# A change to a kernel

A Trainium2 kernel in Tile. Each change is traced through the code before it is run; then its result is given, and at the end why.

## The inputs

From the reference program:

~~~python
D_MODEL = 1024
BATCH = 1
SEQ = 256
DEPTH = 1
N_HEADS_A = 8
HEAD_DIM = 64
WIDTH_A = N_HEADS_A * HEAD_DIM
IDX_HEADS = 8
IDX_DIM = 64
TOPK_MAX = 256
N_HEADS_B = 8
WIDTH_B = N_HEADS_B * HEAD_DIM
N_BUCKETS = 32
MAX_DISTANCE = 128
PEER_HEADS = 8
N_KEYS = 128
N_EXPERTS = N_KEYS * N_KEYS
PEER_QDIM = 256
PEER_HALF = PEER_QDIM // 2
PEER_TOPK = 16
Q_BLOCK = 128
TOK_CHUNK = 128
EPS = 1e-6
IN_SPLIT_SIZES = (WIDTH_A, WIDTH_A, WIDTH_A,
                  IDX_HEADS * IDX_DIM, IDX_DIM, IDX_HEADS,
                  WIDTH_B, WIDTH_B, WIDTH_B,
                  D_MODEL, D_MODEL)
IN_WIDTH = 3 * WIDTH_A + IDX_HEADS * IDX_DIM + IDX_DIM + IDX_HEADS + 3 * WIDTH_B + 2 * D_MODEL
MEM_LEN = 256
CONV_CH = D_MODEL // 4
MOBA_WIDTH = D_MODEL // 2
N_MOBA_HEADS = MOBA_WIDTH // HEAD_DIM
GLA_WIDTH = D_MODEL // 4
N_GLA_HEADS = 4
GLA_DV = GLA_WIDTH // N_GLA_HEADS
GLA_DK = GLA_DV // 2
GLA_KEY_WIDTH = N_GLA_HEADS * GLA_DK
GLA_GATE_RANK = 16
GLA_CHUNK = 64
def setup_inputs(seed=0):
    out = dict(first_inputs(seed))
    for name, value in second_inputs(seed + 1).items():
        if name != "x":
            out[name + "_2"] = value
    return out
def setup_inputs(seed=0):
    import zlib
    import numpy as np
    out = dict(_drawn_inputs(seed))
    spreads = {}
    factors = {'b_ada': 3.869,
     'norm1_g': 3.13,
     'norm2_g': 2.907,
     'sc_conv_b_2': 6.102,
     'gla_b_gate_2': 8.0,
     'gla_norm_g_2': 4.015,
     'norm_xattn_g_2': 8.0,
     'norm_mem_g_2': 7.302,
     'ffn_conv_b_2': 23.552,
     'norm_ffn_g_2': 8.0}
    for name, (base, spread) in spreads.items():
        noise = np.random.default_rng([zlib.crc32(name.encode()), seed]).standard_normal(out[name].shape)
        drawn = base * np.exp(spread * noise) if base else spread * noise
        out[name] = __import__('jax').numpy.asarray(drawn.astype(out[name].dtype))
    for name, factor in factors.items():
        out[name] = (out[name] * factor).astype(out[name].dtype)
    return out
~~~

## The kernel

This version passes the check below. Parts that the changes do not touch are left out, as marked.

~~~python
import math
from contextlib import ExitStack
import numpy as np
import concourse.bass as bass
import concourse.tile as tile
from concourse import mybir
FT = mybir.dt.float32
FR = mybir.dt.float32r
BF = mybir.dt.bfloat16
U32 = mybir.dt.uint32
AF = mybir.ActivationFunctionType
OP = mybir.AluOpType
AX = mybir.AxisListType
PSUM = bass.MemoryType.PSUM
DRAM = bass.MemoryType.DRAM
T = 256
D = 1024
KT = 8
EPS = 1e-6
NEG = -3.0e38
TAKEN = -3.4e38
STICKS = "01ggg0gg1g20gg1g3g2g3gg2gg3"
SPLIT = 4
FIRST = 2
N_PRE = (33, 37, 40)
ROUTE_PER = (1, 1, 2)
class Scratch:
    def __init__(self, flat):
        self.flat, self.at, self.names = flat, 0, {}
    def tile(self, shape, dtype, name=None, tag=None, bufs=1):
        key = (name, tuple(shape))
        views = self.names.setdefault(key, [])
        if len(views) < bufs:
            n = int(np.prod(shape[1:]))
            v = self.flat[:shape[0], self.at:self.at + n]
            self.at += n
            assert self.at <= self.flat.shape[1]
            if len(shape) == 3:
                v = v.rearrange("p (a b) -> p a b", b=shape[2])
            elif len(shape) == 4:
                v = v.rearrange("p (a b c) -> p a b c", b=shape[2], c=shape[3])
            views.append(v if dtype == FT else v.bitcast(dtype))
        else:
            views.append(views.pop(0))
        return views[-1]
class Turns:
    def __init__(self, scratch, turns):
        self.scratch, self.turns = scratch, turns
    def tile(self, shape, dtype, name=None, tag=None, bufs=None):
        return self.scratch.tile(shape, dtype, name="w_" + name, bufs=bufs or self.turns)
class Net:
    def __init__(self, ctx, tc, ap, dbg=None):
        self.ctx = ctx
        self.tc, self.nc, self.ap, self.dbg = tc, tc.nc, ap, dbg or (lambda *a: None)
        self.const = ctx.enter_context(tc.tile_pool(name="const", bufs=1))
        self.raw = ctx.enter_context(tc.tile_pool(name="raw", bufs=4))
        self.split_p = ctx.enter_context(tc.tile_pool(name="split", bufs=3))
        self.psp = ctx.enter_context(tc.tile_pool(name="ps", bufs=2, space=PSUM))
        self.hnp = ctx.enter_context(tc.tile_pool(name="hnp", bufs=1, side="right"))
        self.dram = ctx.enter_context(tc.tile_pool(name="dram", bufs=1, space=DRAM))
    def ps(self, shape, tag="mm"):
        return self.psp.tile(shape, FT, name="ps_" + tag, tag=tag, bufs={"acc": 4, "mm": 2, "sm": 2}[tag])
    def weights(self, src, eng="v", hl=None, behind=None):
        nc = self.nc
        raw = self.raw.tile([128, 1024], FT, name="wraw")
        nc.sync.dma_start(raw, src)
        h, l = hl or [self.split_p.tile([128, 1024], FR, name=n) for n in ("wh", "wl")]
        nc.scalar.activation(h, raw, AF.Copy)
        with self.tc.issue_after(behind.ins) if behind else ExitStack():
            (nc.vector if eng == "v" else nc.gpsimd).tensor_tensor(l, raw, h.bitcast(FT), op=OP.subtract)
        return h, l
    def hi_lo(self, name):
        return [self.hnp.tile([128, KT, T], FR, name=f"{name}{i}", tag=f"hn{i}") for i in range(2)]
# ... lines 74 to 87 left out
    def split_scaled(self, h, l, src, g):
        nc = self.nc
        nc.scalar.activation(h, src, AF.Copy, scale=g)
        self.last_low = nc.vector.scalar_tensor_tensor(l, src, g, h.bitcast(FT), op0=OP.mult, op1=OP.subtract)
    def mm3(self, out, a, b, first, last, **kw):
        mm = self.nc.tensor.matmul
        mm(out, a[0], b[0], start=first, stop=False, **kw)
        mm(out, a[0], b[1], start=False, stop=False, **kw)
        self.last_mm = mm(out, a[1], b[0], start=False, stop=last, **kw)
    def fm_block(self, w, x, kts=KT, off=0, out=None):
        ps = self.ps([128, T]) if out is None else out
        for k in range(kts):
            o = off + k * 128
            self.mm3(ps, (w[0][:, o:o + 128], w[1][:, o:o + 128]), (x[0][:, k, :], x[1][:, k, :]),
                     k == 0, k == kts - 1)
        return ps
    def tm_block(self, src, x, ncol, engs, consume):
        per = 1024 // ncol
        ps = [self.ps([128, ncol], "acc") for _ in range(2)]
# ... lines 107 to 115 left out
        for tb in range(2):
            consume(tb, ps[tb])
    def exp_ln_table(self, after):
        with self.tc.issue_after(after.ins):
            i = self.nc.scalar.add_instruction(mybir.InstLoadActFuncSet(
                act_func_set_id=6, name=self.nc.get_next_instruction_name(), engine=mybir.EngineType.Activation))
        return i.ins
    def rsqrt(self, pool, out, ms, shape):
        nc = self.nc
        r = pool.tile(shape, FT, name="rs_r")
        with self.tc.issue_after(self.table):
            nc.scalar.activation(r, ms, AF.Ln)
            self.last_exp = nc.scalar.activation(r, r, AF.Exp, scale=-0.5)
        t = pool.tile(shape, FT, name="rs_t")
        nc.vector.tensor_mul(t, r, r)
        nc.vector.tensor_mul(t, t, ms)
        nc.vector.tensor_scalar(t, t, -0.5, 1.5, op0=OP.mult, op1=OP.add)
        nc.vector.tensor_mul(out, r, t)
    def squares(self, pool, tot, x, j, eng=None):
        nc = self.nc
        sq = pool.tile([128, T], FT, name="sq", bufs=4 if eng else 2) if j else tot
        nc.scalar.activation(sq, x[:, j], AF.Square)
        if j:
            (eng or nc.vector).tensor_tensor(tot, tot, sq, op=OP.add)
    def square_sum(self, tot):
        ps = self.ps([128, 2], "sm")
        for tb in range(2):
            self.last_sum = self.nc.tensor.matmul(ps[:, tb:tb + 1], tot[:, tb * 128:tb * 128 + 128],
                                                  self.ones[:, :1], start=True, stop=True)
        return ps
    def rstd(self, pool, ps):
        ms = pool.tile([128, 2], FT, name="ms")
        self.nc.vector.tensor_scalar(ms, ps, 1.0 / D, EPS, op0=OP.mult, op1=OP.add)
        r = pool.tile([128, 2], FT, name="rcol")
        self.rsqrt(pool, r, ms, [128, 2])
        return r
    def spread(self, pool, rc, name):
        nc = self.nc
        r = pool.tile([128, T], FT, name=name)
        dg = pool.tile([128, 2, 128], FT, name="diag")
        ps = self.ps([128, 2, 128], "sm")
        for tb in range(2):
            nc.vector.tensor_scalar(dg[:, tb], self.ident, rc[:, tb:tb + 1], None, op0=OP.mult)
            self.last_sum = nc.tensor.matmul(ps[:, tb], self.ones, dg[:, tb], start=True, stop=True)
        nc.scalar.activation(r, ps.rearrange("p a b -> p (a b)"), AF.Copy)
        return r
    def all_squares(self, pool, x, name):
        tot = pool.tile([128, T], FT, name=name)
        for j in range(KT):
            self.squares(pool, tot, x, j)
        return tot
    def constants(self):
        nc, c = self.nc, self.const
        self.relx = c.tile([128, 256], FT, name="relx")
        nc.gpsimd.iota(self.relx, pattern=[[1, 256]], base=-128, channel_multiplier=-1,
                       allow_small_or_imprecise_dtypes=True)
        diag = self.relx[:, 128:256]
        self.ident = c.tile([128, 128], FT, name="ident")
        nc.vector.tensor_scalar(self.ident, diag, 0.0, None, op0=OP.is_equal)
        self.ones = c.tile([128, 128], FT, name="ones")
        nc.vector.memset(self.ones, 1.0)
        self.io128 = c.tile([128, 128], FT, name="io128")
        nc.gpsimd.iota(self.io128, pattern=[[1, 128]], base=0, channel_multiplier=0,
                       allow_small_or_imprecise_dtypes=True)
        self.vecs = c.tile([128, 7, 8], FT, name="vecs")
        self.b_ada = c.tile([128, 48], FT, name="b_ada")
        self.mod = c.tile([128, 48], FT, name="mod")
        self.gs = c.tile([128, 2, 8], FT, name="gs")
    def load_cond(self, pool):
        nc = self.nc
        row = pool.tile([1, D], FT, name="crow")
        nc.sync.dma_start(row, self.ap["c"])
        nc.scalar.dma_start(self.vecs, self.ap["vecs"])
        nc.scalar.dma_start(self.b_ada, self.ap["b_ada"])
        self.cond = pool.tile([128, D], FT, name="cond")
        for z in range(2):
            cs = slice(512 * z, 512 * z + 512)
            ps = self.ps([128, 512], "mm")
            nc.tensor.matmul(ps, self.ones[0:1, :], row[:, cs], start=True, stop=True)
            self.last_act = nc.scalar.activation(self.cond[:, cs], ps, AF.Silu)
        self.condd = self.dram.tile([1, D], FT, name="condd")
        nc.scalar.dma_start(self.condd, self.cond[0:1, :])
    def ada_one(self, pool, j, w=None):
        nc = self.nc
        if w is None:
            w = self.raw.tile([128, D], FT, name="wraw")
        nc.sync.dma_start(w, self.ap["w_ada"][j])
        junk = pool.tile([128, D], FT, name="junk")
        return nc.vector.scalar_tensor_tensor(junk, w, 1.0, self.cond, op0=OP.mult, op1=OP.mult,
                                              accum_out=self.mod[:, j:j + 1])
    def ada_end(self, j0, j1):
        self.nc.vector.tensor_add(self.mod[:, j0:j1], self.mod[:, j0:j1], self.b_ada[:, j0:j1])
    def adaln(self, pool, y, r):
        nc = self.nc
        hl = self.hi_lo("hn2")
        for k in range(KT):
            z = pool.tile([128, T], FT, name="hn", tag="yt", bufs=2)
            nc.vector.tensor_mul(z, y[:, k], r)
            shift = self.mod[:, 24 + k:25 + k]
            nc.scalar.activation(hl[0][:, k], z, AF.Identity, bias=shift)
            nc.vector.scalar_tensor_tensor(hl[1][:, k], z, shift, hl[0][:, k].bitcast(FT), op0=OP.add, op1=OP.subtract)
        return hl
    def first_mixer(self):
        nc, tc, ap = self.nc, self.tc, self.ap
        with ExitStack() as es:
            x1 = es.enter_context(tc.tile_pool(name="x1", bufs=1, side="right"))
            x = self.x = x1.tile([128, KT, T], FT, name="x")
            P = es.enter_context(tc.tile_pool(name="m1", bufs=1))
            A = es.enter_context(tc.tile_pool(name="m1a", bufs=1))
            self.cm = P.tile([128, 256], FT, name="cm")
            nc.vector.tensor_scalar(self.cm, self.relx, 0.0, NEG, op0=OP.is_gt, op1=OP.mult)
            self.lower = P.tile([128, 128], FT, name="lower")
            nc.vector.tensor_scalar(self.lower, self.relx[:, 128:], 0.0, None, op0=OP.is_lt)
            self.upper = P.tile([128, 128], FT, name="upper")
            nc.vector.tensor_scalar(self.upper, self.relx[:, 128:], 0.0, None, op0=OP.is_gt)
            self.load_cond(A)
            nc.sync.dma_start(x, ap["x"])
            self.table = self.exp_ln_table(self.last_act)
            tot = P.tile([128, KT, T], FT, name="sqs", tag="bias1")
            for k in range(0, KT, 2):
                nc.scalar.activation(tot[:, k:k + 2], x[:, k:k + 2], AF.Square)
                if k:
                    nc.gpsimd.tensor_tensor(tot[:, :2], tot[:, :2], tot[:, k:k + 2], op=OP.add)
            ps = self.ps([128, 2], "sm")
            for i in range(4):
                tb = i % 2
                nc.tensor.matmul(ps[:, tb:tb + 1], tot[:, i // 2, tb * 128:tb * 128 + 128], self.ones[:, :1],
                                 start=i == 0, stop=i > 1, skip_group_check=True)
            hn = self.hi_lo("hn0")
            qi = P.tile([128, 4, T], FT, name="qi", tag="qx")
            accs = [self.ps([128, T], "acc") for _ in range(4)]
            first = []
            def first_block(hl):
                i = len(first)
                first.append([0, self.weights(ap["w_in"][i], "ggvv"[i], hl)])
            def first_products(k):
                for i, e in enumerate(first):
                    w = e[1]
                    for kk in range(e[0], k + 1):
                        o = slice(kk * 128, kk * 128 + 128)
                        self.mm3(accs[i], (w[0][:, o], w[1][:, o]), (hn[0][:, kk], hn[1][:, kk]), kk == 0, kk == KT - 1)
                    e[0] = k + 1
                    if k == KT - 1:
                        self.last_copy = nc.scalar.activation(qi[:, i], accs[i], AF.Copy)
            spare = [P.tile([128, 2, D], FR, name=f"w0{i}", tag=t) for i, t in enumerate(("pT0", "hm1"))]
            more = [P.tile([128, D], FT, name="wada_" + t, tag=t)
                    for t in ("kx", "pT1", "bias0", "ya0", "ya1", "yb0", "yb1", "va", "vb")]
            def ada_pair(k):
                if k < KT:
                    self.ada_one(A, 8 + k, more.pop() if more else None)
                    self.last_ada = self.ada_one(A, k)
            for k in range(3):
                ada_pair(k)
            with tc.issue_after(self.last_ada.ins):
                r = self.spread(P, self.rstd(P, ps), "rstd")
            xr = P.tile([128, KT, T], FT, name="xr", tag="sga")
            for k in range(0, KT, 2):
                nc.gpsimd.tensor_tensor(xr[:, k:k + 2], x[:, k:k + 2], r[:, None, :].to_broadcast([128, 2, T]),
                                        op=OP.mult)
            for k in range(KT):
                ada_pair(k + 3)
                self.ada_end(k, k + 1)
                self.ada_end(8 + k, 9 + k)
                nc.vector.scalar_tensor_tensor(self.gs[:, 0, k:k + 1], self.mod[:, 8 + k:9 + k], 1.0,
                                               self.vecs[:, 0, k:k + 1], op0=OP.add, op1=OP.mult)
                y = P.tile([128, T], FT, name="y1", bufs=2)
                for t in (hn[0][:, k], y):
                    nc.scalar.activation(t, xr[:, k], AF.Identity, scale=self.gs[:, 0, k:k + 1],
                                         bias=self.mod[:, k:k + 1])
                with tc.issue_after(self.last_ada.ins):
                    nc.vector.tensor_tensor(hn[1][:, k], y, hn[0][:, k].bitcast(FT), op=OP.subtract)
                if k in (0, 2, 4, 5):
                    first_block([t[:, len(first)] for t in spare] if len(first) < 2 else None)
                first_products(k)
            W = es.enter_context(tc.tile_pool(name="m1w", bufs=2))
# ... lines 291 to 293 left out
            def behind():
                if todo:
                    self.ada_one(A, todo.pop(0))
            def blk():
                w = self.weights(wsrc[nb[0]], "g")
                nb[0] += 1
                if nb[0] > 17:
                    behind()
                return self.fm_block(w, hn)
            def fm(name, n, scale=1.0):
                t = P.tile([128, n, T], FT, name=name, tag=name[0] + "x")
                for j in range(n):
                    self.last_copy = nc.scalar.activation(t[:, j], blk(), AF.Copy, scale=scale)
                return t
            def tm(name):
                t = P.tile([128, 2, 512], FT, name=name)
                self.tm_block(wsrc[nb[0]:nb[0] + 4], hn, 512, "gg",
                              lambda tb, ps: nc.scalar.activation(t[:, tb], ps, AF.Copy))
                nb[0] += 4
                return t
            qi_last = self.last_copy
            ki = P.tile([128, T], FT, name="ki")
            wiT = P.tile([128, T], FT, name="wiT")
# ... lines 317 to 320 left out
            wi = P.tile([128, 2, 8], FT, name="wi")
            ps = self.ps([128, 2, 8], "sm")
            for tb in range(2):
                nc.tensor.transpose(ps[:, tb], wiT[64:72, tb * 128:tb * 128 + 128], self.ident[64:72, 64:72])
            nc.vector.tensor_copy(wi, ps)
            with tc.issue_after(qi_last.ins):
                bk = P.tile([32, 384], FT, name="bk")
                nc.scalar.dma_start(bk, ap["bucket"])
                rb = P.tile([32, 8], FT, name="rb")
                nc.scalar.dma_start(rb, ap["rel_bias"])
                ps = self.ps([128, 384], "sm")
                nc.tensor.matmul(ps[:8], rb, bk, start=True, stop=True)
                rr = P.tile([8, 384], FT, name="rr")
                nc.vector.tensor_copy(rr, ps[:8])
                line = self.dram.tile([8, 384], FT, name="line")[:, :]
                nc.scalar.dma_start(line, rr)
                rows = self.dram.tile([128, 8 * 384], FT, name="rows")[:, :]
                nc.scalar.dma_start(rows, bass.AP(tensor=line.tensor, offset=line.offset, ap=[[0, 128], [1, 8 * 384]]))
                bias = []
                for tb in range(2):
                    n = 128 * (tb + 1)
                    b = P.tile([128, 8, n], FT, name=f"bias{tb}")
# ... lines 343 to 346 left out
            for tb in range(2):
                n = 128 * (tb + 1)
                cm = self.cm[:, 256 - n:]
                acc = P.tile([128, n], FT, name=f"acc{tb}")
                def add(h0, ps):
                    rel = W.tile([128, 512], FT, name="rel")
                    nh = ps.shape[1]
                    rv = rel[:, :nh * n].rearrange("p (a b) -> p a b", b=n)
                    nc.scalar.activation(rv, ps, AF.Relu)
                    for i in range(nh):
                        h = h0 + 2 * i
                        nc.vector.scalar_tensor_tensor(acc, rv[:, i], wi[:, tb, h:h + 1], cm if h == 0 else acc,
                                                       op0=OP.mult, op1=OP.add)
                self.scores(qi, ki, tb, n, slice(0, 4), add)
                m8 = W.tile([128, 8], FT, name="m8")
# ... lines 362 to 371 left out
            def dsa(tb, lg, hs, ps):
                d = lg[:, hs]
                nc.vector.scalar_tensor_tensor(d, ps, 0.125, d, op0=OP.mult, op1=OP.add)
                nc.vector.tensor_add(d, d, sel[tb][:, None, :].to_broadcast(list(ps.shape)))
                return d
# ... lines 377 to 380 left out
            ya = [P.tile([128, 4, T], FR, name=f"ya{i}") for i in range(2)]
# ... lines 382 to 384 left out
            yb = [P.tile([128, 4, T], FR, name=f"yb{i}") for i in range(2)]
            sg = [P.tile([128, 8, T], FT, name=nm) for nm in ("sga", "sgb")]
# ... lines 387 to 405 left out
            for j2 in range(4):
                wa = self.weights(ap["w_proj"][2 * j2], "g")
                wb = self.weights(ap["w_proj"][2 * j2 + 1])
                for i in range(2):
                    j = 2 * j2 + i
                    pa = self.fm_block(wa, ya, 4, i * 512)
                    m = W.tile([128, T], FT, name="m")
                    nc.vector.tensor_mul(m, pa, sg[0][:, j])
                    pb = self.fm_block(wb, yb, 4, i * 512)
                    m2 = W.tile([128, T], FT, name="m2")
# ... lines 416 to 418 left out
            tot = P.tile([128, T], FT, name="tot")
            gs = self.gs[:, 1]
            nc.vector.scalar_tensor_tensor(gs, self.mod[:, 32:40], 1.0, self.vecs[:, 1], op0=OP.add, op1=OP.mult)
            y2 = P.tile([128, KT, T], FT, name="y2", tag="sga")
# ... lines 423 to 429 left out
            self.xd = self.dram.tile([128, KT, T], FT, name="xd")
# ... lines 431 to 434 left out
    def scores(self, q, k, tb, n, pairs, consume):
        per = min(512 // n, pairs.stop - pairs.start)
        for g in range(pairs.start, pairs.stop, per):
            pss = [self.ps([128, per, n], "acc") for _ in range(2)]
            for i in range(per):
                for p in range(2):
                    s = slice(64 * p, 64 * p + 64)
                    kk = k[s, g + i, :n] if len(k.shape) == 3 else k[s, :n]
                    self.nc.tensor.matmul(pss[p][:, i], q[s, g + i, tb * 128:tb * 128 + 128], kk, start=True, stop=True)
            for p in range(2):
                consume(2 * g + p, pss[p])
    def probs(self, P, q, k, H, causal, lgs, logits, scale=None, ready=None):
        nc = self.nc
        dst = (P.tile([128, H, T], FT, name="pT0"), P.tile([128, H, 128 if causal else T], FT, name="pT1"))
        todo = []
        sts = [P.tile([128, 3, H], FT, name=f"st{tb}") for tb in range(2)]
# ... lines 451 to 477 left out
        for z, (tb, hs) in enumerate(todo):
# ... lines 479 to 481 left out
            t = self.ps([128, sbs, len(hl), 128], "sm" if ready is None or z % 2 == 0 else "mm")
# ... lines 483 to 497 left out
            ps = self.ps([128, T], "sm")
# ... lines 499 to 506 left out
    def stick(self, W, hp, qb, kb, vb, yb):
# ... lines 508 to 516 left out
        az = W.tile([128, 2, 384], FT, name="az")
        lb = W.tile([128, 2, 384], FT, name="lb")
        l1 = W.tile([128, 2, 384], FT, name="l1")
# ... lines 520 to 526 left out
        def diag(t):
            return t.rearrange("q p (a b) -> q p a b", b=128)[:, :, 0::2, :]
# ... lines 529 to 533 left out
            ps = self.ps([128, 384], "sm")
# ... lines 535 to 544 left out
        ps = self.ps([128, T], "sm")
# ... lines 546 to 554 left out
    def peer(self):
        nc, tc, ap = self.nc, self.tc, self.ap
        hn = self.hn2
        P = self.ctx.enter_context(tc.tile_pool(name="p1", bufs=1))
        with ExitStack() as es:
            W = es.enter_context(tc.tile_pool(name="p1w", bufs=2))
            big = P.tile([128, 128, T], FT, name="big")
            flat = big.rearrange("p a b -> p (a b)")
            tail = Scratch(flat[:, 16384:])
            def carve(name, *shape, dtype=FT):
                return tail.tile([128, *shape], dtype, name=name)
# ... lines 566 to 578 left out
            iB = [P.tile([128, T], BF, name=f"iB{c}") for c in range(2)]
            gB = [P.tile([128, T], BF, name=f"gB{z}") for z in range(3)]
            io4 = P.tile([128, 128, 4], BF, name="io4")
# ... lines 582 to 634 left out
            def exps():
                with tc.issue_after(self.last_act.ins):
                    for ie in ies:
                        nc.scalar.activation(ie[:, 2], ie[:, 2], AF.Exp)
            def gates(tb):
                ie = ies[tb]
                g = ie[:, 2].rearrange("p (h k) -> p h k", h=8)
                st = P.tile([128, 8], FT, name="gst")
# ... lines 643 to 645 left out
                ps = self.ps([128, 3, 128], "sm")
# ... lines 647 to 657 left out
            def u_block(e, t, eng):
                ps = self.fm_block(self.weights(ap["peer_u"][e], eng), hn, out=self.ps([128, T], ("mm", "acc", "acc")[e % 3]))
                if t:
                    g = W.tile([128, T], FT, name="gelu", bufs=1)
                    self.last_act = nc.scalar.activation(g[:, :t], ps[:, :t], AF.Gelu)
                    nc.vector.tensor_mul(big[:, e, :t], big[:, e, :t], g[:, :t])
                if t < T:
                    self.last_act = nc.scalar.activation(big[:, e, t:], ps[:, t:], AF.Gelu)
            def route(t, n):
                shape = [128, 2, 128, 4]
                def spread(x, t):
                    x = x[:, t:t + 8].rearrange("p (g t) -> p g t", t=4)
                    return x[:, :, None, :].to_broadcast(shape)
                def onehot(name, a, x, op):
                    o = W.tile(shape, BF, name=name)
                    nc.vector.tensor_tensor(o, a, spread(x, t), op=op)
                    return o
# ... lines 675 to 680 left out
                    ps = self.ps([128, 4, 128], "sm")
# ... lines 682 to 706 left out
            def v_coef(e):
                c = W.tile([128, 2, T], FR, name="c", tag=("oa", "ob0", "ob1")[e % 3])
                self.split(c[:, 0], c[:, 1], big[:, e])
                return c
            def v_part(e, j, c, w):
                self.mm3(acc[j // 2][:, j % 2], (w[0][:, 128 * j:128 * j + 128], w[1][:, 128 * j:128 * j + 128]),
                         (c[:, 0], c[:, 1]), e == 0 and j % 2 == 0, e == 127, skip_group_check=True)
            for e in range(126):
                if e == 64:
                    self.cond = late.tile([128, D], FT, name="cond")
# ... lines 717 to 719 left out
                    x = self.x = late.tile([128, KT, T], FT, name="x")
# ... lines 721 to 723 left out
                if e == 96:
                    self.ada_end(40, 48)
                    g23 = late.tile([128, 2, 8], FT, name="g23")
                    nc.vector.tensor_mul(g23[:, 0], self.vecs[:, 2], self.vecs[:, 3])
                    nc.vector.tensor_mul(g23[:, 1], g23[:, 0], self.mod[:, 40:48])
                    xg = self.xg = late.tile([128, KT, T], FT, name="xg")
# ... lines 730 to 748 left out
    def xg_split(self, pool, x, g, name, tag=None):
        nc = self.nc
        hl = [pool.tile([128, KT, T], FR, name=f"{name}{i}", tag=tag[i] if tag else f"{name}{i}") for i in range(2)]
        for k in range(0, KT, 2):
            y = pool.tile([128, 2, T], FT, name="xgt", tag="yt", bufs=2)
            for i in range(2):
                nc.vector.tensor_scalar(y[:, i], x[:, k + i], self.vecs[:, g, k + i:k + i + 1], None, op0=OP.mult)
            self.split(hl[0][:, k:k + 2], hl[1][:, k:k + 2], y)
        return hl
    def second_mixer(self):
# ... lines 759 to 761 left out
        kv = self.late.tile([128, 4, T], FT, name="memkv")
# ... lines 763 to 765 left out
        P = self.late
        W = Turns(P, 2)
# ... lines 768 to 771 left out
        def load():
            i = nb[0]
            nb[0] += 1
            return self.weights(wsrc[i], "g"), i
        def project(behind=None):
            w, i = load()
            ps = self.ps([128, T], ("mm", "acc", "acc")[i % 3])
            with tc.issue_after(behind.ins) if behind else ExitStack():
                return self.fm_block(w, hl, out=ps)
        for _ in range(4):
            ahead.append(project())
        self.table = self.exp_ln_table(self.last_act)
        t = [P.tile([128, T], FT, name=f"t{i}") for i in range(2)]
        fg2 = P.tile([128, 8], FT, name="fg2")
        nc.vector.tensor_mul(fg2, self.vecs[:, 2], self.vecs[:, 2])
        for j in range(KT):
            sq = W.tile([128, T], FT, name="sq", bufs=3)
# ... lines 789 to 795 left out
        m1 = P.tile([128, 2], FT, name="ms1")
        m2 = P.tile([128, 2], FT, name="ms2")
        rc = P.tile([128, 2], FT, name="rc3")
        rc1 = P.tile([128, 2], FT, name="rc1")
# ... lines 800 to 802 left out
        nc.vector.tensor_scalar(rc1, m1, EPS, None, op0=OP.mult)
# ... lines 804 to 807 left out
        r8 = P.tile([128, 2, T], FT, name="r8")
        nc.vector.tensor_scalar(r8[:, 0], r, 0.125, None, op0=OP.mult)
        nc.vector.tensor_scalar(r8[:, 1], r, 32 ** -0.5, None, op0=OP.mult)
        def blk(dst, rs):
            ps = ahead.pop(0) if ahead else project()
            nc.vector.tensor_mul(dst, ps[:dst.shape[0]], rs[:dst.shape[0]])
        def fm(name, n, rs):
            t = P.tile([128, n, T], FT, name=name)
            for j in range(n):
                blk(t[:, j], rs)
            return t
        def tm(name):
            t = P.tile([128, 2, 512], FT, name=name)
            self.tm_block(wsrc[nb[0]:nb[0] + 4], hl, 512, "gg",
                          lambda tb, ps: nc.scalar.activation(t[:, tb], ps, AF.Identity, scale=rc[:, tb:tb + 1]))
            nb[0] += 4
            return t
        relm = P.tile([128, 256], FT, name="relm")
        nc.vector.tensor_scalar(relm, self.relx, 0.0, -1.0e30, op0=OP.is_gt, op1=OP.mult)
        nc.vector.tensor_add(relm, relm, self.relx)
        Y = es.enter_context(tc.tile_pool(name="m2y", bufs=1))
        y = [Y.tile([128, KT, T], FR, name=f"y2{i}") for i in range(2)]
        lr = P.tile([16, T], FT, name="lr")
# ... lines 831 to 837 left out
        k = P.tile([128, 4, T], FT, name="mk")
# ... lines 839 to 843 left out
        def moba(tb, lg, hs, ps):
            n = lg.shape[2]
            for i, h in enumerate(range(hs.start, hs.stop, 2)):
                nc.vector.scalar_tensor_tensor(lg[:, h], relm[:, 256 - n:], 2.0 ** -(h + 1), ps[:, i],
                                               op0=OP.mult, op1=OP.add)
            return lg[:, hs]
        steps = self.probs(P, q, k, 8, True, [P.tile([128, 8, 128 * (tb + 1)], FT, name=f"mlg{tb}") for tb in range(2)],
# ... lines 851 to 857 left out
        cw = P.tile([128, 2, 4], FT, name="cw")
        nc.scalar.dma_start(cw, ap["sc_conv"])
        V = Turns(Scratch(self.xg.rearrange("p a b -> p (a b)")), 2)
        for j in range(2):
            ub = V.tile([128, T + 2], FT, name="ub")
            cc = V.tile([128, T], FT, name="cc")
# ... lines 864 to 868 left out
            cbt = V.tile([128, T], FT, name="cbt")
# ... lines 870 to 881 left out
    def conv(self, out, ub, w):
        nc = self.nc
        nc.vector.tensor_scalar(out, ub[:, 0:T], w[:, 0:1], w[:, 3:4], op0=OP.mult, op1=OP.add)
        for j in (1, 2):
            nc.vector.scalar_tensor_tensor(out, ub[:, j:j + T], w[:, j:j + 1], out, op0=OP.mult, op1=OP.add)
    def gla(self, P, W, y, lr, gq, gk):
        nc, ap = self.nc, self.ap
        L = Scratch(P.flat[:, :2 * D])
        gw = P.tile([16, 128], FT, name="gw")
        nc.scalar.dma_start(gw, ap["gla_w"])
        gb = P.tile([128, 1], FT, name="gb")
        nc.scalar.dma_start(gb, ap["gla_b"])
        gn = P.tile([128, 64], FT, name="gn")
        nc.scalar.dma_start(gn, bass.AP(tensor=ap["gla_g"].tensor, offset=ap["gla_g"].offset, ap=[[0, 128], [1, 64]]))
        ps = self.ps([128, T], "sm")
        nc.tensor.matmul(ps, gw, lr, start=True, stop=True)
        az = P.tile([128, T], FT, name="gaz")
        b = P.tile([128, T], FT, name="gcum")
        nc.scalar.activation(az, ps, AF.Abs, bias=gb)
        nc.scalar.activation(az, az, AF.Exp, scale=-1.0)
        nc.scalar.activation(az, az, AF.Ln, bias=1.0)
        nc.vector.tensor_scalar(b, ps, gb, 0.0, op0=OP.add, op1=OP.min)
        nc.vector.tensor_sub(az, b, az)
        keep = P.tile([128, T], FT, name="gkeep")
# ... lines 906 to 909 left out
        eb = P.tile([128, T], FT, name="geb")
        qd = P.tile([128, T], FT, name="gqd")
        kd = P.tile([128, T], FT, name="gkd")
        ke = P.tile([128, T], FT, name="gke")
        nc.scalar.activation(eb, b, AF.Exp, scale=i16)
        nc.scalar.activation(kd, b, AF.Exp, scale=-i16)
        bl = P.tile([128, 4], FT, name="gbl")
# ... lines 917 to 924 left out
        ps = self.ps([128, 2, 128], "sm")
        for tb in range(2):
            nc.tensor.transpose(ps[:, tb], ke[:, tb * 128:tb * 128 + 128], self.ident)
        keT = P.tile([128, 2, 128], FT, name="gkeT")
        nc.vector.tensor_copy(keT, ps)
        S = []
        for n in range(3):
            pp = slice(64 * (n % 2), 64 * (n % 2) + 64)
            ps = self.ps([128, T], "sm")
            nc.tensor.matmul(ps, keT[pp, n // 2], gvo[pp, n // 2, :256], start=True, stop=True)
            s = P.tile([128, T], FT, name=f"gS{n}")
# ... lines 936 to 944 left out
        msk = P.tile([128, 64], FT, name="gmask")
        nc.vector.tensor_scalar(msk[:64], self.relx[:64, 128:192], 0.0, None, op0=OP.is_ge)
        nc.vector.tensor_scalar(msk[64:], self.relx[64:, 192:256], 0.0, None, op0=OP.is_ge)
        at = P.tile([128, 2, 4, 64], FT, name="gat")
# ... lines 949 to 959 left out
        po = self.ps([128, 2, 4, 64], "sm")
# ... lines 961 to 972 left out
        sq = L.tile([128, 8, 64], FT, name="gsq")
        pov = po.rearrange("p a h e -> p (a h) e")
        nc.scalar.activation(sq, pov, AF.Square)
        ms = P.tile([128, 8], FT, name="gms")
        nc.vector.tensor_reduce(ms, sq, axis=AX.X, op=OP.add)
        nc.vector.tensor_scalar(ms, ms, 1.0 / 64, EPS, op0=OP.mult, op1=OP.add)
        rs = P.tile([128, 8], FT, name="grs")
        self.rsqrt(P, rs, ms, [128, 8])
        o = L.tile([128, 8, 64], FT, name="go")
        nc.vector.tensor_tensor(o, pov, rs[:, :, None].to_broadcast([128, 8, 64]), op=OP.mult)
        nc.vector.tensor_tensor(o, o, gn[:, None, :].to_broadcast([128, 8, 64]), op=OP.mult)
        sg = L.tile([128, 2, 256], FT, name="gsg")
# ... lines 985 to 992 left out
        ps = self.ps([128, 2, T], "sm")
# ... lines 994 to 998 left out
    def mem_prep(self, P):
        nc, ap = self.nc, self.ap
        mem = P.tile([128, KT, T], FT, name="mem", tag="bias1")
        nc.scalar.dma_start(mem, ap["mem"])
        rc = P.tile([128, 2], FT, name="mrc")
        nc.vector.tensor_copy(rc, self.rstd(P, self.square_sum(self.all_squares(P, mem, "tot"))))
        hl = self.xg_split(P, mem, 5, "hm", ("pT0", "hm1"))
        return hl, self.spread(P, rc, "mrstd"), rc
    def mem_kv(self, P, mem):
        nc, ap = self.nc, self.ap
        hl, r, rc = mem
        k = P.tile([128, 2, T], FT, name="mk0", tag="qx")
        v = P.tile([128, 2, T], FT, name="mv0", tag="kx")
# ... lines 1012 to 1016 left out
        self.kvd = self.dram.tile([2, 128, 2, T], FT, name="kvd")
        nc.scalar.dma_start(self.kvd[0], k)
        nc.scalar.dma_start(self.kvd[1], v)
    def next_norm(self):
        return self.hi_lo("nh"), self.norms.tile([128, T], FT, name="nt")
    def add_norm(self, x, j, ps, g, hl, tot, eng=None):
        nc, N = self.nc, self.norms
        nc.vector.tensor_add(x[:, j], ps, x[:, j])
        self.split_scaled(hl[0][:, j], hl[1][:, j], x[:, j], self.vecs[:, g, j:j + 1])
        self.squares(N, tot, x, j, eng)
    def xattn(self):
        nc, tc, ap = self.nc, self.tc, self.ap
        x = self.x
        P = Scratch(self.late.flat[:, 8208:16384])
        W = Turns(P, 2)
        hl, tot = self.h4
        q = P.tile([128, 2, T], FT, name="xq")
        ws = [self.weights(ap["xq"][j], "g") for j in range(2)]
        nrc = P.tile([128, 2, 2], FT, name="nrc")
        def ready(j):
            with tc.issue_after(self.last_sum.ins) if j else ExitStack():
                ps = self.fm_block(ws[j], hl)
            nc.vector.tensor_copy(q[:, j], ps)
            if j == 0:
                rc = self.rstd(P, self.square_sum(tot))
                nc.vector.tensor_scalar(nrc[:, 0], rc, 0.125, None, op0=OP.mult)
                nc.vector.tensor_scalar(nrc[:, 1], rc, -0.125, None, op0=OP.mult)
        *_, p = self.probs(P, q, self.mk, 4, False, [P.tile([128, 4, T], FT, name=f"xlg{tb}") for tb in range(2)],
                           lambda tb, lg, hs, ps: ps, nrc, ready)
        Y = self.fr = self.ctx.enter_context(tc.tile_pool(name="fr", bufs=3))
        y = [Y.tile([128, 2, T], FR, name=f"xy{i}", bufs=1) for i in range(2)]
# ... lines 1048 to 1055 left out
    def ffn(self):
        nc, tc, ap = self.nc, self.tc, self.ap
        x = self.x
        NB = 22
        P = Scratch(self.late.flat[:, 16384:])
        W = Turns(P, 3)
        Y = self.fr
        hl, tot = self.h5
        cw = P.tile([128, 2 * NB, 4], FT, name="fcw")
        nc.scalar.dma_start(cw, ap["ffn_conv"])
        fg = P.tile([128, D], FT, name="fg")
        nc.scalar.dma_start(fg, bass.AP(tensor=ap["final_g2"].tensor, offset=ap["final_g2"].offset,
                                        ap=[[0, 128], [1, D]]))
        xt = P.tile([128, 2, D], FT, name="xt")
        ubs = []
        for i in range(4):
            ub = P.tile([128, T + 2], FT, name=f"fub{i}")
# ... lines 1073 to 1075 left out
        def product(i, z, tag, behind=None):
            w = self.weights(ap["ffn_up"][2 * i + z], "vg"[z ^ (i < 2)], behind=behind)
            return self.fm_block(w, hl, out=self.ps([128, T], tag))
        def up(i, early=()):
            uc = []
            for z in range(2):
# ... lines 1082 to 1084 left out
                o = W.tile([128, T], FT, name=f"fo{z}")
                self.conv(o, ub, cw[:, 2 * i + z])
                uc.append(o)
            s = W.tile([128, T], FT, name="fs")
            self.last_act = nc.scalar.activation(s, uc[0], AF.Silu)
            nc.vector.tensor_mul(s, s, uc[1])
            c = [Y.tile([128, T], FR, name=f"fc{z}") for z in range(2)]
            self.split(c[0], c[1], s)
            return c
        def down(i, c, w, tb, z):
            K = 64 if i == NB - 1 else 128
            t = slice(tb * 128, tb * 128 + 128)
            cs = slice(512 * z, 512 * z + 512)
            self.mm3(acc[tb][z], (c[0][:K, t], c[1][:K, t]), (w[0][:K, cs], w[1][:K, cs]), i == 0, i == NB - 1)
        def transpose_x(tb):
            for j0 in range(0, 8, 4):
                ps = self.ps([128, 4, 128], "sm")
                for j in range(4):
                    nc.tensor.transpose(ps[:, j], x[:, j0 + j, tb * 128:tb * 128 + 128], self.ident)
                nc.scalar.activation(xt[:, tb, j0 * 128:j0 * 128 + 512], ps.rearrange("p a b -> p (a b)"), AF.Copy)
# ... lines 1105 to 1122 left out
        xf = P.tile([128, 2, D], FT, name="xf")
        for tb in range(2):
            ss = W.tile([128, 4], FT, name="oss")
            for z in range(2):
# ... lines 1127 to 1130 left out
                jk = W.tile([128, 512], FT, name="ojk")
                nc.scalar.activation(jk, xt[:, tb, cs], AF.Square, accum_out=ss[:, z:z + 1])
                nc.gpsimd.tensor_tensor(xf[:, tb, cs], xt[:, tb, cs], fg[:, cs], op=OP.mult)
            nc.vector.tensor_add(ss[:, 2:3], ss[:, 0:1], ss[:, 1:2])
            nc.vector.tensor_scalar(ss[:, 2:3], ss[:, 2:3], 1.0 / D, EPS, op0=OP.mult, op1=OP.add)
            self.rsqrt(W, ss[:, 3:4], ss[:, 2:3], [128, 1])
            for z in range(2):
                cs = slice(512 * z, 512 * z + 512)
                if z:
                    nc.scalar.activation(xf[:, tb, cs], xf[:, tb, cs], AF.Copy, scale=ss[:, 3:4])
                else:
                    nc.vector.tensor_scalar(xf[:, tb, cs], xf[:, tb, cs], ss[:, 3:4], None, op0=OP.mult)
                nc.sync.dma_start(ap["out"][tb * 128:tb * 128 + 128, cs], xf[:, tb, cs])
    def run(self):
        self.constants()
        self.first_mixer()
        self.peer()
        self.second_mixer()
        self.xattn()
        self.ffn()
def _fm(w, cols):
    k = w.shape[0] // 128
    b = w[:, cols].reshape(k, 128, len(cols) // 128, 128)
    return b.transpose(2, 1, 0, 3).reshape(len(cols) // 128, 128, k * 128)
def _tm(w, cols):
    per = 1024 // len(cols)
    b = w[:, cols].reshape(8 // per, per, 128, len(cols))
    return b.transpose(0, 2, 1, 3).reshape(8 // per, 128, 1024)
def _col(v):
    return v.reshape(-1, 128).T
def _bucket():
    n = np.clip(255 - np.arange(384), 0, None)
    nf = np.maximum(n, 1).astype(np.float32)
    large = 16 + (np.log(nf / np.float32(16)) / np.float32(math.log(128 / 16)) * np.float32(16)).astype(np.int32)
    b = np.where(n < 16, n, np.minimum(large, 31))
    return (np.arange(32)[:, None] == b[None, :]).astype(np.float32)
def prepare(inputs):
    i = {k: np.asarray(v) for k, v in inputs.items()}
    ar = np.arange
    o = {}
    o["x"] = i["x"][0].T.reshape(8, 128, 256).transpose(1, 0, 2)
    o["mem"] = i["mem_2"][0].T.reshape(8, 128, 256).transpose(1, 0, 2)
    o["c"] = i["c"]
    o["w_ada"] = i["w_ada"][0].T.reshape(48, 128, 1024)
    o["b_ada"] = _col(i["b_ada"][0])
    o["vecs"] = np.stack([_col(v) for v in (
        i["norm1_g"][0], i["norm2_g"][0], i["final_g"], i["norm_mix_g_2"][0], i["norm_xattn_g_2"][0],
        i["norm_mem_g_2"][0], i["norm_ffn_g_2"][0])], axis=1)
    w = i["w_in"][0]
    kiwi = np.concatenate([ar(2048, 2112), ar(2112, 2120), ar(2048, 2104)])
    o["w_in"] = np.concatenate([
        _fm(w, ar(1536, 2048)), _fm(w, kiwi), _fm(w, ar(0, 512)), _fm(w, ar(512, 1024)), _tm(w, ar(1024, 1536)),
        _fm(w, ar(2120, 2632)), _fm(w, ar(2632, 3144)), _tm(w, ar(3144, 3656)), _fm(w, ar(3656, 5704))])
    o["bucket"] = _bucket()
    o["rel_bias"] = i["rel_bias"]
    pa = _fm(i["w_proj_a"][0], ar(1024)).reshape(4, 2, 128, 512).transpose(0, 2, 1, 3)
    pb = _fm(i["w_proj_b"][0], ar(1024)).reshape(4, 2, 128, 512).transpose(0, 2, 1, 3)
    o["w_proj"] = np.stack([pa, pb], axis=1).reshape(8, 128, 1024)
    o["w_out"] = _fm(i["w_out"][0], ar(1024))
    o["peer_wq"] = _fm(i["peer_wq"][0], ar(2048))
    o["sub_keys"] = i["peer_sub_keys"][0].reshape(16, 128, 128).transpose(2, 0, 1)
    o["peer_u"] = i["peer_u"][0].reshape(128, 128, 8, 128).transpose(1, 3, 2, 0).reshape(128, 128, 1024)
    o["peer_v"] = i["peer_v"][0].reshape(128, 128, 1024).transpose(1, 0, 2)
    w = i["w_in_2"][0]
    lr = np.concatenate([ar(3072, 3088), ar(3072 - 112, 3072)])
    cv = np.concatenate([np.concatenate([ar(256 + 128 * j, 384 + 128 * j), ar(512 + 128 * j, 640 + 128 * j),
                                         ar(128 * j, 128 * j + 128)]) for j in range(2)])
    gvo = ar(768 + 1536 + 256, 768 + 1536 + 256 + 512)
    o["w_in2"] = np.concatenate([
        _fm(w, lr), _fm(w, ar(2304, 2560)), _fm(w, ar(768, 1280)), _tm(w, gvo), _fm(w, ar(1280, 1792)),
        _tm(w, ar(1792, 2304)), _fm(w, cv)])
    o["sc_conv"] = np.concatenate([i["sc_conv_w_2"][0], i["sc_conv_b_2"][0][None]], 0).reshape(4, 2, 128).transpose(2, 1, 0)
    o["gla_w"] = i["gla_w_gate_2"][0]
    o["gla_b"] = i["gla_b_gate_2"][0][:, None]
    o["gla_g"] = i["gla_norm_g_2"]
    o["w_out2"] = _fm(i["w_out_2"][0], ar(1024))
    o["xq"] = _fm(i["xattn_wq_2"][0], ar(256))
    wkv = i["xattn_wkv_2"][0]
    o["xkv"] = np.concatenate([_fm(wkv, ar(256)), _tm(wkv, ar(256, 512))])
    o["xo"] = _fm(i["xattn_wo_2"][0], ar(1024)).reshape(2, 4, 128, 256).transpose(0, 2, 1, 3).reshape(2, 128, 1024)
    a = np.concatenate([ar(2752), ar(2688, 2752)]).reshape(22, 1, 128)
    up = np.concatenate([a, a + 2752], 1).reshape(-1)
    o["ffn_up"] = _fm(i["ffn_w_up_2"][0], up)
    cw = np.concatenate([i["ffn_conv_w_2"][0], i["ffn_conv_b_2"][0][None]], 0)[:, up]
    o["ffn_conv"] = cw.reshape(4, 44, 128).transpose(2, 1, 0)
    o["ffn_down"] = i["ffn_w_down_2"][0][a.reshape(-1)].reshape(22, 128, 1024)
    o["final_g2"] = i["final_norm_g_2"][None]
    return {k: np.ascontiguousarray(v) for k, v in o.items()}
def kernel(**inputs):
    import concourse.bacc as bacc
    from concourse.bass_utils import run_bass_kernel_spmd
    arrays = prepare(inputs)
    nc = bacc.Bacc("TRN2", target_bir_lowering=False, num_devices=1)
    ap = {k: nc.dram_tensor(f"in_{k}_dram", a.shape, mybir.dt.from_np(a.dtype), kind="ExternalInput").ap()
          for k, a in arrays.items()}
    ap["out"] = nc.dram_tensor("out_0_dram", (T, D), FT, kind="ExternalOutput").ap()
    with tile.TileContext(nc) as tc, ExitStack() as ctx:
        Net(ctx, tc, ap).run()
    r = run_bass_kernel_spmd(nc, [{f"in_{k}_dram": a for k, a in arrays.items()}], core_ids=[0])
    return r.results[0]["out_0_dram"].reshape(1, T, D)
~~~

## The check

Each version is built for the chip and then run in the instruction-level simulator with its race detector on. The run must end, and the outputs must be finite and agree with the reference within bounds. A version can fail by a data race, a semaphore race, a deadlock, NaN or inf, wrong values, a read of memory that it has not written, or a refusal by the build. The simulator fills memory that was never written with NaN and refuses most reads of bytes that still belong to an earlier tile. Tile gives a tile its slot at its first write; tiles of one tag take their slots in the order in which the code first writes them, while other ready work may be reordered; a deadlock over slots is found when the kernel is built.

## Change 1, to the kernel above

~~~diff
--- before.py
+++ after.py
@@ -185,14 +185,16 @@
         nc = self.nc
         row = pool.tile([1, D], FT, name="crow")
         nc.sync.dma_start(row, self.ap["c"])
-        nc.scalar.dma_start(self.vecs, self.ap["vecs"])
-        nc.scalar.dma_start(self.b_ada, self.ap["b_ada"])
+        self.col = pool.tile([128, KT], FT, name="ccol")
+        nc.sync.dma_start(self.col, self.ap["c_col"])
         self.cond = pool.tile([128, D], FT, name="cond")
         for z in range(2):
             cs = slice(512 * z, 512 * z + 512)
             ps = self.ps([128, 512], "mm")
             nc.tensor.matmul(ps, self.ones[0:1, :], row[:, cs], start=True, stop=True)
             self.last_act = nc.scalar.activation(self.cond[:, cs], ps, AF.Silu)
+        with self.tc.issue_after(self.last_act.ins):
+            self.last_act = nc.scalar.activation(self.col, self.col, AF.Silu)
         self.condd = self.dram.tile([1, D], FT, name="condd")
         nc.scalar.dma_start(self.condd, self.cond[0:1, :])
     def ada_one(self, pool, j, w=None):
@@ -203,6 +205,13 @@
         junk = pool.tile([128, D], FT, name="junk")
         return nc.vector.scalar_tensor_tensor(junk, w, 1.0, self.cond, op0=OP.mult, op1=OP.mult,
                                               accum_out=self.mod[:, j:j + 1])
+    def ada_col(self, ps, j, w):
+        nc = self.nc
+        if w is None:
+            w = self.raw.tile([128, D], FT, name="wraw")
+        nc.sync.dma_start(w, self.ap["w_ada"][8 + j])
+        for k in range(KT):
+            self.last_mm = nc.tensor.matmul(ps, w[:, k * 128:k * 128 + 128], self.col[:, k:k + 1], start=k == 0, stop=k == KT - 1)
     def ada_end(self, j0, j1):
         self.nc.vector.tensor_add(self.mod[:, j0:j1], self.mod[:, j0:j1], self.b_ada[:, j0:j1])
     def adaln(self, pool, y, r):
@@ -229,18 +238,25 @@
             self.upper = P.tile([128, 128], FT, name="upper")
             nc.vector.tensor_scalar(self.upper, self.relx[:, 128:], 0.0, None, op0=OP.is_gt)
             self.load_cond(A)
-            nc.sync.dma_start(x, ap["x"])
+            sq = P.tile([128, KT, T], FT, name="sqs", tag="bias1")
+            for k in range(0, KT, 2):
+                nc.sync.dma_start(x[:, k:k + 2], ap["x"][:, k:k + 2])
+                nc.scalar.activation(sq[:, k:k + 2], x[:, k:k + 2], AF.Square)
+                if k % 4:
+                    nc.vector.tensor_add(sq[:, k - 2:k], sq[:, k - 2:k], sq[:, k:k + 2])
+            nc.scalar.dma_start(self.vecs, self.ap["vecs"])
+            nc.scalar.dma_start(self.b_ada, self.ap["b_ada"])
             self.table = self.exp_ln_table(self.last_act)
-            tot = P.tile([128, KT, T], FT, name="sqs", tag="bias1")
-            for k in range(0, KT, 2):
-                nc.scalar.activation(tot[:, k:k + 2], x[:, k:k + 2], AF.Square)
-                if k:
-                    nc.gpsimd.tensor_tensor(tot[:, :2], tot[:, :2], tot[:, k:k + 2], op=OP.add)
-            ps = self.ps([128, 2], "sm")
-            for i in range(4):
-                tb = i % 2
-                nc.tensor.matmul(ps[:, tb:tb + 1], tot[:, i // 2, tb * 128:tb * 128 + 128], self.ones[:, :1],
-                                 start=i == 0, stop=i > 1, skip_group_check=True)
+            ps = self.ps([128, T], "sm")
+            for i, k in enumerate((0, 1, 4, 5)):
+                nc.tensor.matmul(ps, self.ones, sq[:, k], start=i == 0, stop=i == 3)
+            r = P.tile([128, T], FT, name="rstd")
+            ms = P.tile([128, T], FT, name="msb")
+            nc.vector.tensor_scalar(ms, ps, 1.0 / D, EPS, op0=OP.mult, op1=OP.add)
+            self.rsqrt(P, r, ms, [128, T])
+            bg = P.tile([128, KT], FT, name="bg")
+            nc.vector.scalar_tensor_tensor(bg, self.b_ada[:, 8:16], 1.0, self.vecs[:, 0], op0=OP.add, op1=OP.mult)
+            ada = [self.ps([128, 4], "sm") for _ in range(2)]
             hn = self.hi_lo("hn0")
             qi = P.tile([128, 4, T], FT, name="qi", tag="qx")
             accs = [self.ps([128, T], "acc") for _ in range(4)]
@@ -262,29 +278,24 @@
                     for t in ("kx", "pT1", "bias0", "ya0", "ya1", "yb0", "yb1", "va", "vb")]
             def ada_pair(k):
                 if k < KT:
-                    self.ada_one(A, 8 + k, more.pop() if more else None)
+                    self.ada_col(ada[k % 2][:, k // 2:k // 2 + 1], k, more.pop() if more else None)
                     self.last_ada = self.ada_one(A, k)
-            for k in range(3):
-                ada_pair(k)
-            with tc.issue_after(self.last_ada.ins):
-                r = self.spread(P, self.rstd(P, ps), "rstd")
             xr = P.tile([128, KT, T], FT, name="xr", tag="sga")
             for k in range(0, KT, 2):
                 nc.gpsimd.tensor_tensor(xr[:, k:k + 2], x[:, k:k + 2], r[:, None, :].to_broadcast([128, 2, T]),
                                         op=OP.mult)
             for k in range(KT):
-                ada_pair(k + 3)
+                ada_pair(k)
                 self.ada_end(k, k + 1)
-                self.ada_end(8 + k, 9 + k)
-                nc.vector.scalar_tensor_tensor(self.gs[:, 0, k:k + 1], self.mod[:, 8 + k:9 + k], 1.0,
-                                               self.vecs[:, 0, k:k + 1], op0=OP.add, op1=OP.mult)
+                nc.vector.scalar_tensor_tensor(self.gs[:, 0, k:k + 1], ada[k % 2][:, k // 2:k // 2 + 1], self.vecs[:, 0, k:k + 1],
+                                               bg[:, k:k + 1], op0=OP.mult, op1=OP.add)
                 y = P.tile([128, T], FT, name="y1", bufs=2)
                 for t in (hn[0][:, k], y):
                     nc.scalar.activation(t, xr[:, k], AF.Identity, scale=self.gs[:, 0, k:k + 1],
                                          bias=self.mod[:, k:k + 1])
-                with tc.issue_after(self.last_ada.ins):
+                if True:
                     nc.vector.tensor_tensor(hn[1][:, k], y, hn[0][:, k].bitcast(FT), op=OP.subtract)
-                if k in (0, 2, 4, 5):
+                if k in (0, 1, 2, 3):
                     first_block([t[:, len(first)] for t in spare] if len(first) < 2 else None)
                 first_products(k)
             W = es.enter_context(tc.tile_pool(name="m1w", bufs=2))
@@ -1171,7 +1182,10 @@
     o["x"] = i["x"][0].T.reshape(8, 128, 256).transpose(1, 0, 2)
     o["mem"] = i["mem_2"][0].T.reshape(8, 128, 256).transpose(1, 0, 2)
     o["c"] = i["c"]
-    o["w_ada"] = i["w_ada"][0].T.reshape(48, 128, 1024)
+    o["c_col"] = _col(i["c"][0])
+    w = i["w_ada"][0]
+    o["w_ada"] = np.concatenate([w[:, :1024].T.reshape(8, 128, 1024), _fm(w, ar(1024, 2048)),
+                                 w[:, 2048:].T.reshape(32, 128, 1024)])
     o["b_ada"] = _col(i["b_ada"][0])
     o["vecs"] = np.stack([_col(v) for v in (
         i["norm1_g"][0], i["norm2_g"][0], i["final_g"], i["norm_mix_g_2"][0], i["norm_xattn_g_2"][0],
~~~

### Trace

1. Hunks in the diff's order.
   - `load_cond`: the `vecs` and `b_ada` loads leave. `self.col` [128,8] is added in pool A (`ccol`, 32 bytes), loaded on the sync queue, and put through Silu in place after the second `cond` Silu. `last_act` now names that Silu.
   - `ada_col`: new. Eight fp32 matmuls go into one PSUM column from block `w_ada[8 + j]`.
   - `first_mixer` start: x arrives in four DMAs, squares go to `sq` (tag `bias1`), pair sums run on VectorE, and the two loads move here. A ones matmul fills `ps` [128,256] (tag `sm`). New tiles are `msb` and `bg`; `rstd`, `rs_r` and `rs_t` are [128,256]. Two more `sm` tiles are named `ada`.
   - Loop: `ada_pair(k)` replaces `ada_pair(k + 3)` and the three pairs ahead. `gs` is formed from PSUM. First blocks enter at k = 0, 1, 2, 3.
   - `prepare`: `c_col` is added and blocks 8..15 of `w_ada` are re-laid.

2. Is `self.col` written before use? `_col(i["c"][0])` gives col[p,k] = c[128k+p]. The DMA fills all 128x8 elements, the in-place Silu follows, and the matmuls read it afterwards. These are tile accesses that Tile orders. Closed by `nc.sync.dma_start(self.col, self.ap["c_col"])`.

3. Does the act table still suit Silu? `self.table = self.exp_ln_table(self.last_act)` is placed after the column Silu, which is itself placed after the z=1 Silu. Square may run on either side, since the Trainium skill lists cheap functions as filler in every set, though Square is not among its named examples. Ln in `rsqrt` sits under `issue_after(self.table)`. No Silu is printed after the load in this phase.

4. Does `ada_col` compute the right product? `_fm(w, ar(1024, 2048))` gives block[j][p, 128k+c] = w[128k+p, 1024+128j+c]. The matmul with lhsT `w[:, k*128:...]` and moving `col[:, k:k+1]` yields, at output partition c, the sum over p of w·c, accumulated for k = 0..7. That equals mod column 8+j before its bias. Block counts are 8+8+32 = 48, so `ada_one` at j = 16 and above keeps its rows. `w` is set anew by `w = i["w_in"][0]`.

5. Is the algebra of `gs` kept? `bg` = (b_ada[8:16] + 1)·vecs0, and `gs` = ada·vecs0 + bg = (ada + b + 1)·vecs0, as before. VectorE takes one PSUM tensor input here, the other tensor is in SBUF, and the scalar is an SBUF column. That is legal.

6. Who now writes `self.mod[:, 8:16]`? Nobody. Printed readers use k, 24+k, 32:40 and 40:48; `ada_end` for 8+k is gone. Some reads of `mod` are left out; nothing printed reads those columns.

7. Do `vecs` and `b_ada` arrive before `bg`? They are issued on the scalar queue ahead of `bg` in code order, and Tile makes the VectorE read wait on the loads. `ada_end(0, 1)` comes later still.

8. The squares by hand. k=0: squares of 0,1. k=2: `k % 4` is 2, so sq[0:2] += sq[2:4]. k=4: squares only. k=6: sq[4:6] += sq[6:8]. The matmuls take 0, 1, 4, 5, with start at i=0 and stop at i=3. With `ones` stationary, every partition gets the token's total over 1024 channels. `ms` = total/1024 + EPS, and `rsqrt` is called with [128,T]. `r` is therefore already the broadcast that `spread` used to make, and the removed `spread` block takes no needed wait with it.

9. Can the `sm` tag lock up? It has 2 slots. `ps` is written first, then `ada[0]` at k=0, then `ada[1]` at k=1, which needs the slot of `ps`. That tile's last reader is the `ms` instruction, whose inputs are only x squares and `ones`, so it releases. Next `sm` users are the `wi` transposes and the bias matmul, after the loop. Both `ada` tiles end with the `gs` reads of k = 6 and 7. No cycle.

10. Does a second group in one bank spoil the first? ada[0] holds columns for k = 0, 2, 4, 6. At k=2 the start flag clears the bank's written-bits, not its data, as the Trainium skill's PSUM page says, and column 0 is a finished sum by then. The eight matmuls of one group share the same inputs, `w` and `col`, and Tile gives TensorE instructions on one bank of a tile queue order. Finding: no partial sum is open when the next start comes.

11. May TensorE write column 1 of ada[0] while VectorE reads column 0? Same bank and quadrants would collide. It is one tile, and Tile serializes any same-bank pair of two engines within a tensor. Closed.

12. Slots of the weights. `more` has nine tiles and is popped for k = 0..7: vb, va, yb1, yb0, ya1, ya0, bias0, pT1; `kx` is never written, so it takes no slot. `ada_one` takes raw slots in turn with `first_block`. Blocks 0 and 1 go to `spare`; blocks 2 and 3 take two of the three `wh`/`wl` slots. The four accs fill the four `acc` slots. `first_products(k)` catches up from e[0] to k, so each block covers 0..7 once.

13. Is there an engine cycle? At k, TensorE needs the `ada_col` DMA, VectorE then makes `gs`, ScalarE `hn`, VectorE the low part, TensorE the products. The code is executable in written order and each slot's release precedes the write that needs it. The dropped `issue_after(self.last_ada.ins)` was placement only; the `y` and `hn` dependencies remain.

14. Attributes: `last_sum` is no longer set early. Its printed reader in `xattn` follows `mem_prep`, whose `square_sum` and `spread` set it. `last_mm` is reset by `mm3`. `last_exp` is still set in `rsqrt`.

15. Space: `msb` adds 1024 bytes, `rs_r` and `rs_t` about 992 each, `bg` and `ccol` 32 each, about 3 KiB per partition. The printed tiles of this phase are const 3232, raw 16384, split 24576, hnp 16384, x 8192, P about 103200, A about 12256, and W about 26700 if `stick` is given the two-turn pool: near 206 KiB before growth. The Trainium skill puts usable SBUF near 208 KiB. The pool given to `stick`, and the topk and `sel` lines, are left out, so no total can be formed. This remains a real risk that printed lines do not prove.

16. Weighing. Layout, algebra, written-bits and slot order all close. The riskiest new access is the VectorE read of `ada[k % 2]` beside later TensorE writes to that bank, closed by Tile's same-bank ordering and by `stop=k == KT - 1`. The one open doubt is a refusal for space. The forecast is that the version builds, ends and agrees with the reference.

Verdict before the run: it passes the check (chance of passing: 77 in 100).

### Result

The version was refused by the build.

~~~text
ValueError: Not enough space for pool "m1w" with 26.0625 kb per partition, max_allocated=0 in MemoryType.SB. There was 24.75 kb per partition left
  Pool allocated at kernel.py:301
  line 1241, in kernel: with tile.TileContext(nc) as tc, ExitStack() as ctx:
~~~

## Trying a fix

Step 15 found this fault as an open risk: its growth of about 3 KiB leaves pool `m1w` 24.75 kb where 26.0625 kb is needed, 1344 bytes short. A repair must place `msb`, `rs_r` and `rs_t` in storage already reserved; the spent columns of `sq` suffice.

~~~diff
--- before.py
+++ after.py
@@ -252,7 +252,7 @@
                 nc.tensor.matmul(ps, self.ones, sq[:, k], start=i == 0, stop=i == 3)
             r = P.tile([128, T], FT, name="rstd")
-            ms = P.tile([128, T], FT, name="msb")
+            ms = sq[:, 6]
             nc.vector.tensor_scalar(ms, ps, 1.0 / D, EPS, op0=OP.mult, op1=OP.add)
-            self.rsqrt(P, r, ms, [128, T])
+            self.rsqrt(Scratch(sq[:, 2:4].rearrange("p a b -> p (a b)")), r, ms, [128, T])
             bg = P.tile([128, KT], FT, name="bg")
             nc.vector.scalar_tensor_tensor(bg, self.b_ada[:, 8:16], 1.0, self.vecs[:, 0], op0=OP.add, op1=OP.mult)
~~~

The patch returns 1024 bytes of `msb` and 992 each of `rs_r` and `rs_t`, 3008 in all against 1344 missing. Columns 2, 3 and 6 of `sq` are last read by the pair sums, and the matmuls read 0, 1, 4 and 5. Tile orders the rewrites, and the next printed use of tag `bias1` comes later. The new risk is a longer hold of that slot, or a second fault hidden behind the refusal; both look small. Chance of passing: 88 in 100.

The patched version passed the check.

The run confirms that the build now finds room and that the outputs agree; the patched version was not run on a chip. The patch cures the shortage by reusing spent columns of `sq`. The slot of tag `bias1` is now held until `rsqrt` ends, and the printed phase shows no earlier writer that needs it. The try's "must" was too strong: only 1344 bytes had to be found, and by the count above the `rsqrt` line alone returns 1984, while the `msb` line alone returns 1024, too few. Neither of the two changed lines was run alone. No other printed place calls for mending.

## Why change 1 failed

Every SBUF pool open when `m1w` is entered counts against it, and a slot is as large as the largest tile of its tag. This follows from the message and the allocation rule. Before the change, [128, 2] temporaries took 32 bytes each and there was no `msb`. The growth is 3072 bytes, which implies 1728 spare bytes before it (not run). The patch leaves 64 bytes of growth, `bg` and `ccol`.

On a chip. The build refuses this version, so no program exists and nothing reaches a chip.

The trace in hindsight. Step 15 went wrong. It put the phase "near 206 KiB before growth", the growth at "about 3 KiB" and the limit "near 208 KiB", then stopped at "no total can be formed". Its own listed figures sum to 210924 bytes. Adding 3072 gives 213996, which is about 1,200 above the limit of about 208 KiB (about 212,800). Its figure for W assumed that `stick` is given the two-turn pool, and the message's 26.0625 kb (26688 bytes) bears that figure out. With that assumption any unseen tiles could only raise the total, so the sum already pointed to a refusal.

Its figure for A is also low: `crow`, `cond` and `junk` are 4096 each, so 12288 before `ccol`, not 12256. Step 16 then left space as "the one open doubt", still forecast a build, and named as riskiest a PSUM access already closed in step 11. The [128, T] shape passed to `rsqrt` was noted in step 8, and step 15 charged its cost rightly; only the sum was not finished. The patched version showed no second fault.

To carry over. When a change widens a helper's temporaries, as `rsqrt` from [128, 2] to [128, T] here, charge each widened tag and each new tile to its pool and finish the sum against usable SBUF. If the listed tiles alone already exceed the limit, unseen tiles are no reason to leave the total open.
